# A change to a kernel

A Trainium2 kernel in raw Bass. Each change is traced through the code before it is run; then its result is given, and at the end why.

## The inputs

From the reference program:

~~~python
D_MODEL = 2048
BATCH = 1
SEQ = 256
DEPTH = 1
CHUNK = 64
PLE_DIM = 256
DN_HEADS = 16
DN_HEAD_DIM = 128
DN_WIDTH = DN_HEADS * DN_HEAD_DIM
SHORT_CONV = 4
CONV_CH = D_MODEL
CONV_KERNEL = 31
N_BRANCHES = 2
EPS = 1e-6
IN_SIZES = (3 * DN_WIDTH,
            DN_WIDTH,
            DN_HEADS,
            DN_HEADS,
            2 * CONV_CH,
            CONV_CH,
            N_BRANCHES * D_MODEL)
IN_COLS = sum(IN_SIZES)
N_HEADS = 16
QK_NOPE_DIM = 128
ROPE_DIM = 64
V_HEAD_DIM = 128
Q_LORA_RANK = 512
KV_LORA_RANK = 512
MLA_WIDTH = N_HEADS * V_HEAD_DIM
CONV_WIDTH = D_MODEL
CONV_K = 3
ROPE_THETA = 10000.0
RMS_EPS = 1e-6
BLOCK_Q = 128
IN_SPLIT = [
    Q_LORA_RANK,
    KV_LORA_RANK,
    ROPE_DIM,
    MLA_WIDTH,
    CONV_WIDTH,
    CONV_WIDTH,
    CONV_WIDTH,
    CONV_WIDTH,
    D_MODEL,
    D_MODEL,
]
IN_TOTAL = sum(IN_SPLIT)
_drawn_inputs = setup_inputs
def setup_inputs(seed=0):
    out = dict(first_inputs(seed))
    for name, value in second_inputs(seed + 1).items():
        if name != "x":
            out[name + "_2"] = value
    return out
def setup_inputs(seed=0):
    import zlib
    import numpy as np
    out = dict(_drawn_inputs(seed))
    spreads = {}
    factors = {'b_gate': 8.0,
     'b_dw': 2.892,
     'ln_b': 6.536,
     'pre_norm_g_2': 2.822,
     'q_a_norm_g_2': 8.0,
     'kv_a_norm_g_2': 8.0,
     'post_norm_g_2': 5.432}
    for name, (base, spread) in spreads.items():
        noise = np.random.default_rng([zlib.crc32(name.encode()), seed]).standard_normal(out[name].shape)
        drawn = base * np.exp(spread * noise) if base else spread * noise
        out[name] = __import__('jax').numpy.asarray(drawn.astype(out[name].dtype))
    for name, factor in factors.items():
        out[name] = (out[name] * factor).astype(out[name].dtype)
    return out
~~~

## The kernel

This version passes the check below. Parts that the changes do not touch are left out, as marked.

~~~python
from contextlib import ExitStack
import concourse.bass as bass
from concourse import mybir
ALU = mybir.AluOpType
ACT = mybir.ActivationFunctionType
AX = mybir.AxisListType
F32 = mybir.dt.float32
F32R = mybir.dt.float32r
I32 = mybir.dt.int32
P = 128
TOK = 256
TT = TOK // P
D = 2048
KT = D // P
NB = 512
NJ = D // NB
CT = NB // P
# ... lines 18 to 22 left out
LEAD = 3
LO_CREDIT = 2 * RAW
EPS = 1e-6
ROW_BYTES = 512
OWN_BYTES = 49 * 1024
HEADS, DK = 16, 128
# ... lines 29 to 73 left out
R_DW, R_BDW, R_LNG, R_LNB, R_GPRE, R_GPRE2, R_CW2, R_SC = 0, 31, 32, 33, 34, 35, 36, 40
N_ROWS = R_SC + 3 * SHORT
SQ_X, SQ_LN, SQ_MIX, SQ_PLE, SQ_PLE1, SQ_X2, SQ_OUT, SQ_OUT1 = range(1, 9)
RSTD_X, RSTD_LN, RSTD_MIX, RSTD_PLE, RSTD_PLE1, RSTD_X2, RSTD_QA, RSTD_KV, RSTD_OUT, RSTD_OUT1 = range(1, 11)
OP_HT, OP_X1, OP_H2, OP_LAT = 0, NJ, 2 * NJ, 3 * NJ
OP_M, OP_ATTN, OP_Y = 0, NJ, 2 * NJ
ROWS_X = TT
ROWS_PLE = ROWS_X + TT * NJ
# ... lines 82 to 90 stand in the diff
TR_GAINS, TR_NARROW, TR_ROWS = range(1, 4)
SMALL_DECAYS, SMALL_SUM, SMALL_MEAN, SMALL_RSTD, SMALL_P = range(1, 6)
ROW_SLOT = P // KT
# ... lines 94 to 110 left out
        self.kn, self.hn, self.bn = len(halves), sum(n for n, _ in halves), blocks
# ... lines 112 to 150 left out
def op_bank(base, j):
    return 2 * ((j + (base == OP_X1)) % 2)
class Chain:
    def __init__(self, eng, sem):
        self.eng, self.sem, self.n = eng, sem, 0
# ... lines 156 to 158 left out
    def wait(self, lag=0):
        if self.n > lag:
            self.eng.wait_ge(self.sem, self.n - lag)
    def link(self, ins):
        self.inc(ins)
        self.wait()
# ... lines 165 to 173 left out
def build_layer(nc, t, out):
    PH, HALVES = plan()
    ctx = ExitStack()
    sems = {}
    def sem(name):
        if name not in sems:
            sems[name] = ctx.enter_context(nc.semaphore(name))
        return sems[name]
    def sb(name, shape, dt=F32, stack=ctx):
        return stack.enter_context(nc.sbuf_tensor(name, shape, dt))
# ... lines 184 to 203 left out
    with ctx:
        ident = sb("ident", [P, P])
# ... lines 206 to 213 left out
        pc = sb("pc", [P, KT, N_ROWS])
        pc2 = sb("pc2", [P, N_ROWS2])
        lnh = sb("lnh", [P, KT, 2])
        neg_half = sb("neg_half", [P, 1])
# ... lines 218 to 225 left out
        stat = sb("stat", [P, 64])
# ... lines 227 to 299 left out
        with ExitStack() as st:
            s1 = lambda n, shape, dt=F32: sb(n, shape, dt, st)
            mix = s1("mix", [P, TT, D])
# ... lines 303 to 307 left out
            r2h, r2l = s1("r2h", [P, KT, TOK], F32R), s1("r2l", [P, KT, TOK], F32R)
# ... lines 309 to 336 left out
        with ExitStack() as st:
# ... lines 338 to 340 left out
            thz = s1("thz", [P, TT, NB])
            assert nc.sbuf_base <= own_end
        outst, x2r, gpost2 = thm, thc, gpost
# ... lines 344 to 348 left out
        acc = ctx.enter_context(nc.psum_tensor("acc", [P, 2, TT, NB], F32))
        X = ctx.enter_context(nc.psum_tensor("aux", [P, 4, NB], F32))
        landed = [sem(f"raw_landed{i}") for i in range(RAW)]
        hi_ready, lo_ready, w_used = sem("hi_ready"), sem("lo_ready"), sem("w_used")
        acc_free = [sem("acc0_free"), sem("acc1_free")]
        def used(ph, hl, i=0):
            return HL + ph.h0 + hl + 1 + i * ph.hn
        def freed(ph, bl, i=0):
            return 2 * ((ph.b0 + bl) // 2) + 2 + i * ph.bn
        block = ctx.enter_context(nc.Block())
        @block.sync
        def _(sp):
# ... lines 361 to 378 left out
            def place(r, n):
                slot, at = divmod(r * KT, P)
# ... lines 381 to 439 left out
            for x in range(TT):
                for j in range(NJ):
                    js = slice(j * NB, (j + 1) * NB)
                    sp.wait_ge(sem("out_ready"), NJ * x + j + 1)
                    sp.dma_start(tok(out[0])[:, x, js], outst[:, x, js]).then_inc(sem("out_done"), 16)
            sp.wait_ge(sem("out_done"), 16 * TT * NJ)
        @block.gpsimd
        def _(pool):
            c = Chain(pool, sem("pool_order"))
            g = nc.gpsimd
            c.link(g.memset(ident[:], 0.0))
            c.link(g.affine_select(out=ident[:], in_=ident[:], compare_op=ALU.not_equal, fill=1.0, base=0,
                                   pattern=[[-1, P]], channel_multiplier=1))
            pool.sem_inc(sem("mask_ready"), 1)
            c.link(g.memset(neg_half[:], -0.5))
            def rsqrt(dst, src, scale, ready, value, post=None, half=None, square=None):
                pool.wait_ge(ready, value)
                n = src.shape[-1]
                c.link(g.tensor_scalar(dst, src, scale, EPS, ALU.mult, ALU.add))
                c.link(g.tensor_tensor(dst, dst, neg_half[:, 0:1].to_broadcast([P, n]), ALU.pow))
                if post is not None:
                    c.link(g.tensor_scalar(dst, dst, post, None, ALU.mult))
                if half is not None:
# ... lines 463 to 468 stand in the diff
            pool.dma_start(inv_f[:], t["inv_freq"][0].partition_broadcast(P)).then_inc(sem("small_landed"), 16)
            with nc.allow_non_contiguous_dma(reason="256 positions"):
# ... lines 471 to 486 left out
            pool.sem_inc(sem("mask_ready"), 1)
# ... lines 488 to 506 left out
            pool.sem_inc(sem("mask_ready"), 1)
            def read_quarters(land, src, landed):
                for q in range(P // TURN):
                    pool.dma_start(land[q * TURN:(q + 1) * TURN].rearrange("p (m c) -> p m c", c=P),
                                   src[:, q * P:(q + 1) * P].rearrange("(m t) c -> t m c", t=TURN)).then_inc(landed, 16)
            def turn(src, land, n):
                pool.dma_start(tok(turn_dram), src).then_inc(sem("turn_out"), 16)
# ... lines 514 to 549 left out
            rsqrt(var[:], var[:], 1.0 / PARTS, sem("square_ready"), SQ_LN)
# ... lines 551 to 641 left out
            def load_gate(kind, j, n):
                src = gate_dram[kind, bass.ds(j, 1)].rearrange("a p n -> p (a n)")
                pool.dma_start(gth[n].rearrange("p t n -> p (t n)"), src).then_inc(sem(f"tile_landed{n}"), 16)
# ... lines 645 to 674 left out
            for j in range(NJ):
                if j >= 2:
                    pool.wait_ge(sem("op_ready"), j - 1)
# ... lines 678 to 685 stand in the diff
            c.link(g.memset(amask[:], 0.0))
            for at in (0, 2 * P):
                m = amask[:, at:at + P]
                c.link(g.affine_select(out=m, in_=m, compare_op=ALU.is_ge, fill=-1e30, base=0, pattern=[[-1, P]], channel_multiplier=1))
            pool.sem_inc(sem("mask_ready"), 1)
            rsqrt(stat[:, 48:50], stat[:, 44:46], 1.0 / LORA, acc_free[0], freed(PH["QA"], 0))
            rsqrt(stat[:, 50:52], stat[:, 46:48], 1.0 / LORA, acc_free[1], freed(PH["KVA"], 0))
            pool.sem_inc(sem("ost_free"), 1)
            pool.sem_inc(sem("ct_free"), 1)
# ... lines 695 to 703 left out
            for i in range(NJ):
# ... lines 705 to 709 left out
                pool.sem_inc(sem("ost_free"), 1)
                pool.wait_ge(acc_free[1], freed(PH["FC"], 5, i))
                turn(cg[:], turn_land, 2 * i + 1 + TURNS_FC)
                pool.wait_ge(acc_free[1], freed(PH["FC"], 7, i))
# ... lines 714 to 720 left out
                pool.sem_inc(sem("ct_free"), 1)
# ... lines 722 to 726 left out
            pool.dma_start(gpost2[:], t["post_norm_g_2"].partition_broadcast(P)).then_inc(sem("gains_landed"), 16)
            pool.wait_ge(sem("cT_out"), 32 * NJ)
            for q in range(NJ):
                reload(cT_dram, (r2h, r2l), PH["FZ"], 0, q)
            for j in range(NJ - 1):
                pool.wait_ge(sem("m_ready"), OP_Y + j + 1)
# ... lines 733 to 740 stand in the diff
            A = nc.scalar.activation
            def split(h, i=0, hn=0, kn=0):
# ... lines 743 to 746 left out
                act.wait_ge(w_used, h + 1 + i * hn)
                nc.scalar.copy(w_hi[:, h % HL, 0:n], raw[:, k % RAW, x * HALF:x * HALF + n]).then_inc(hi_ready, 1)
            def ahead(ph, hl, i=0):
                split(ph.h0 + hl + LEAD, i, ph.hn, ph.kn)
            def sig(ins, name, value):
                ins.then_inc(sem(name), 1)
                act.wait_ge(sem(name), value)
# ... lines 754 to 756 left out
            def x_scaled(q):
                A(xt[:, 0, q * NB:(q + 1) * NB], xt[:, 0, q * NB:(q + 1) * NB], ACT.Copy, scale=stat[:, 2:3]).then_inc(sem("xn0_ready"), 1)
            def stationary_hi(dst, kt, bank, scale_col, tr_sem, tr_value, hi_sem, hi_value):
                act.wait_ge(tr_sem, tr_value)
                c.inc(A(dst[:, kt], X[:, bank, 0:TOK], ACT.Copy, scale=scale_col[0]))
                sig(A(dst[:, kt + 1], X[:, bank, TOK:2 * TOK], ACT.Copy, scale=scale_col[1]), hi_sem, hi_value)
            def x_hi(m):
                stationary_hi(r1h, 2 * m, m % 4, [pc[:, 2 * m + q, R_GPRE:R_GPRE + 1] for q in range(2)],
                              sem("xT_tr"), m + 1, "op_hi", 2 * OP_HT + m + 1)
            act.wait_ge(sem("rstd_ready"), RSTD_X)
# ... lines 767 to 774 left out
            def decays_softplus():
# ... lines 776 to 780 left out
                act.sem_inc(sem("table_ready"), 1)
            def decays_exp():
# ... lines 783 to 786 left out
                act.sem_inc(sem("table_ready"), 1)
# ... lines 788 to 883 left out
            def own(ph, hl, i, first):
                for n, (evac, _, pad, (_, conv_end), silu, back) in enumerate(OWN_FIRST if first else OWN):
                    if hl == back + 1 and n < 2:
# ... lines 887 to 892 left out
                        squares = cy[:].rearrange("p h n -> p (h n)")
# ... lines 894 to 1064 left out
            def evac_square(dst, ssq, scratch, ph, bl, i, scale=lambda x: 1.0):
                s = (ph.b0 + bl) % 2
                act.wait_ge(w_used, used(ph, 8 * bl + 7, i))
                for x in range(TT):
                    c.link(A(dst(x), acc[:, s, x], ACT.Copy, scale=scale(x)))
                for x in range(TT):
                    A(scratch(x), dst(x), ACT.Square, accum_out=ssq(x)).then_inc(acc_free[s], 1)
                act.wait_ge(acc_free[s], freed(ph, bl, i))
# ... lines 1073 to 1086 left out
            def stationary_block(dst, j, base, scale=lambda kt: 1.0):
                act.wait_ge(sem("op_tr"), base - OP_X1 + j + 1)
                bank0 = op_bank(base, j)
                for q in range(2):
                    for a in range(2):
                        kt = CT * j + 2 * q + a
                        ins = A(dst[:, kt], X[:, bank0 + q, a * TOK:(a + 1) * TOK], ACT.Copy, scale=scale(kt))
                        if a == 0:
                            c.inc(ins)
                    sig(ins, "op_hi", 2 * (base + j) + q + 1)
            def projected(n):
                act.wait_ge(w_used, used(PH["PLEP"], 2 * n + 1))
# ... lines 1099 to 1101 left out
                for x in range(TT):
                    nc.scalar.copy(e[:, x, 2 * n * NB:(2 * n + 1) * NB], acc[:, n, x]).then_inc(acc_free[n], 1)
            ph = PH["PLEP"]
            for hl in range(ph.hn):
# ... lines 1106 to 1108 left out
                if hl == 3:
                    stationary_block(r1h, 0, OP_X1)
                    projected(1)
            ph = PH["PLEG"]
            def ple_gate(j):
                half_tanh(pth, j % 2, used(ph, 8 * j + 7), "tanh_ready")
            def ple_squares(j):
                act.wait_ge(sem("ple_gated"), j + 1)
                for x in range(TT):
                    sig(A(pth[:, x], e[:, x, j * NB:(j + 1) * NB], ACT.Square, accum_out=stat[:, 24 + NJ * x + j:25 + NJ * x + j]),
# ... lines 1119 to 1125 stand in the diff
                if at_block(hl, 0) is not None:
                    ple_gate(at_block(hl, 0))
# ... lines 1128 to 1172 stand in the diff
                        sig(A(pth[:, x], mix[:, x, j * NB:(j + 1) * NB], ACT.Square, accum_out=stat[:, 32 + NJ * x + j:33 + NJ * x + j]),
                            "row_sq", ROWS_PLE + 2 * j + x + 1)
            ahead(PH["KR"], 0)
            act.wait_ge(sem("once_landed"), LANDED_X2_OUT)
            act.wait_ge(sem("rstd_ready"), RSTD_X2)
            latent(PH["QA"], qa_t, 44)
            gain = lambda kt: pc2[:, kt:kt + 1]
            for hl in range(PH["KVA"].hn):
                ahead(PH["KVA"], hl)
                if hl == 4:
                    stationary_block(r1h, 0, OP_LAT, gain)
# ... lines 1184 to 1186 left out
            def heads_evac(dst, bl, i, n=NB):
                act.wait_ge(w_used, used(ph, 2 * bl + 1, i))
                for x in range(TT):
                    nc.scalar.copy(dst(x), acc[:, bl % 2, x, 0:n]).then_inc(acc_free[bl % 2], 1)
# ... lines 1191 to 1194 left out
            for i in range(ph.iters):
                for hl in range(ph.hn):
# ... lines 1197 to 1219 left out
                    if hl == 16:
                        act.wait_ge(w_used, used(ph, 15, i))
                        for x in range(TT):
                            A(cg[:, x], acc[:, 0, x], ACT.Copy, scale=rstd2(x)).then_inc(acc_free[0], 1)
# ... lines 1224 to 1235 left out
            def z_tanh2(j):
                if j:
                    act.wait_ge(acc_free[1 - j % 2], freed(PH["FZ"], j - 1))
# ... lines 1239 to 1254 left out
            for hl in range(ph.hn):
                ahead(ph, hl)
# ... lines 1257 to 1264 stand in the diff
                if hl == 2:
                    turned_hi(r1h, yT, NJ - 2, OP_Y, 2 * (NJ - 1))
                    merged_hi(r1h, NJ - 1, OP_Y, MTR_Y + 1)
# ... lines 1268 to 1280 stand in the diff
            V = nc.vector
            TC2 = TT * GH
            def sig(ins, name, value):
                ins.then_inc(sem(name), 1)
                dve.wait_ge(sem(name), value)
# ... lines 1286 to 1292 left out
            def ahead(ph, hl, i=0):
                split(ph.h0 + hl + LEAD, i, ph.hn)
# ... lines 1295 to 1308 left out
            def gated(dst, tanh, s, done, free):
                dve.wait_ge(w_used, done)
                for x in range(TT):
                    V.scalar_tensor_tensor(dst(x), tanh(x), 1.0, acc[:, s, x], ALU.add, ALU.mult).then_inc(acc_free[s], 1)
                dve.wait_ge(acc_free[s], free)
            dve.sem_inc(lo_ready, LO_CREDIT)
            c.inc(V.memset(upad[:, :, 0:TAPS - 1], 0.0))
            c.wait()
            dve.sem_inc(sem("conv_done"), 1)
# ... lines 1318 to 1323 left out
            sig(V.tensor_tensor(stat[:, 0:2], stat[:, 40:42], stat[:, 42:44], ALU.add), "square_ready", SQ_X)
# ... lines 1325 to 1367 left out
            dve.wait_ge(sem("rstd_ready"), RSTD_X)
# ... lines 1369 to 1553 left out
            def delta(hl, dv):
# ... lines 1555 to 1601 left out
                def v_silu(x):
                    dve.wait_ge(sem("cth_ready"), dv(3, 3))
                    at = slice(x * P, (x + 1) * P)
# ... lines 1605 to 1659 left out
                    sig(V.tensor_copy(var[:], X[:, 0:TT, TOK]), "square_ready", SQ_LN)
                if hl == 4:
                    dve.wait_ge(sem("rstd_ready"), RSTD_LN)
# ... lines 1663 to 1734 left out
            def mix_gain(j):
                js = slice(j * NB, (j + 1) * NB)
# ... lines 1737 to 1752 left out
            squares = lambda k: stat[:, k:k + TT * NJ].rearrange("p (t j) -> p t j", t=TT)
            dve.wait_ge(acc_free[1], freed(ph, NJ - 1))
            sig(V.tensor_reduce(stat[:, 4:6], squares(16), AX.X, ALU.add), "square_ready", SQ_MIX)
# ... lines 1756 to 1760 left out
            def residual(j):
                js = slice(j * NB, (j + 1) * NB)
                dve.wait_ge(sem(f"tile_landed{j % 2}"), 64 + 16 * (j // 2 + 1))
                c.inc(V.scalar_tensor_tensor(mix[:, 0, js], mix[:, 0, js], stat[:, 6:7], xres[:, j % 2, 0], ALU.mult, ALU.add))
                sig(V.scalar_tensor_tensor(mix[:, 1, js], mix[:, 1, js], stat[:, 7:8], xres[:, j % 2, 1], ALU.mult, ALU.add), "op_ready", j + 1)
# ... lines 1766 to 1768 left out
            for hl in range(ph.hn):
                ahead(ph, hl)
                if hl == 1:
                    dve.wait_ge(sem("rstd_ready"), RSTD_MIX)
# ... lines 1773 to 1778 left out
            def ple(j):
                js = slice(j * NB, (j + 1) * NB)
                dve.wait_ge(sem("tanh_ready"), TANH_PLE + j + 1)
                for x in range(TT):
                    V.scalar_tensor_tensor(e[:, x, js], pth[:, x], 1.0, e[:, x, js], ALU.add, ALU.mult).then_inc(acc_free[j % 2], 1)
                dve.wait_ge(acc_free[j % 2], freed(ph, j))
                dve.sem_inc(sem("ple_gated"), 1)
            gained = lambda j: e[:, :, j * NB:(j + 1) * NB] if j < NJ - 1 else xres[:, 0]
            def ple_gain(j):
# ... lines 1788 to 1794 stand in the diff
                if hl in (0, 1, 3):
                    x1_lo((hl + 3) // 2)
# ... lines 1797 to 1801 left out
            last = slice((NJ - 1) * NB, NJ * NB)
            def ple_last(x):
                if x == 0:
                    dve.wait_ge(sem("tile0_act"), TILE0_TANH)
                else:
                    dve.wait_ge(sem("tanh_ready"), TANH_PLE + NJ)
                V.scalar_tensor_tensor(e[:, x, last], pth[:, x], 1.0, e[:, x, last], ALU.add, ALU.mult).then_inc(acc_free[1], 1)
                dve.wait_ge(acc_free[1], freed(ph, NJ - 1) - (TT - 1) + x)
                dve.sem_inc(sem("tile0_dve") if x == 0 else sem("ple_gated"), 1)
            def last_gain(x):
# ... lines 1812 to 1856 stand in the diff
                c.inc(V.tensor_tensor(t1, x1, cos, ALU.mult))
                c.link(V.tensor_tensor(t2, x2, sin, ALU.mult))
# ... lines 1859 to 1861 left out
                c.link(V.tensor_tensor(dst[..., ROPE // 2:], t1, t2, ALU.add))
            def scaled(tile, at, rstd_value, value):
                dve.wait_ge(sem("rstd_ready"), rstd_value)
# ... lines 1865 to 1878 stand in the diff
            ahead(PH["KR"], 0)
            dve.wait_ge(sem("once_landed"), LANDED_X2_OUT)
            dve.wait_ge(w_used, used(PH["KR"], 0))
            sig(V.tensor_copy(krT[0:ROPE], X[0:ROPE, 3, 0:TOK]), "once_ready", ONCE_KR)
            for hl in range(PH["KVA"].hn):
                ahead(PH["KVA"], hl)
                if hl == 1:
                    dve.wait_ge(sem("kr_tr"), 1)
                    dve.wait_ge(sem("rstd_ready"), RSTD_X2)
# ... lines 1888 to 1903 left out
            def conv_branch(i):
                c.link(turned(zsT, turn_land, 2 * i + 2 + TURNS_FC))
                c.link(V.scalar_tensor_tensor(flat(c3), flat(zsT), 0.5, flat(c3), ALU.mult, ALU.mult))
                dve.sem_inc(sem("c_ready"), 1)
# ... lines 1908 to 1994 left out
            def gated_attn(j):
                js = slice(j * NB, (j + 1) * NB)
                gated(lambda x: thm[:, x, js], lambda x: thm[:, x, js], j % 2, used(PH["YM"], 8 * j + 7), freed(PH["YM"], j))
            def merge2(j):
                js = slice(j * NB, (j + 1) * NB)
# ... lines 2000 to 2019 left out
            def out_gain(j):
                js = slice(j * NB, (j + 1) * NB)
                dve.wait_ge(acc_free[j % 2], freed(PH["OUT"], j))
                c.link(V.tensor_tensor(outst[:, :, js], outst[:, :, js], rep(gpost2[:, js], TT), ALU.mult))
            dve.wait_ge(sem("gains_landed"), 48)
            for hl in range(ph.hn):
# ... lines 2026 to 2032 left out
                if hl == 2:
                    turned_lo(r1h, r1l, yT, NJ - 2, OP_Y)
# ... lines 2035 to 2058 stand in the diff
            r1, r2 = (r1h, r1l), (r2h, r2l)
            def gemm(ph, hl, i, ops, kt0, bl, start, stop, n=NB, off=0, kts=2):
                h, b = ph.h0 + hl, ph.b0 + bl
# ... lines 2062 to 2065 left out
                for k in range(kts):
                    at = slice(k * NB + off, k * NB + off + n)
                    for x in range(TT):
                        xs_ = slice(x * P, (x + 1) * P)
                        for m, (a, w) in enumerate(((ops[0], w_hi), (ops[0], w_lo), (ops[1], w_hi))):
                            ins = T.matmul(acc[:, s, x, 0:n], a[:, kt0 + k, xs_], w[:, h % HL, at],
                                           start=start and k == 0 and m == 0, stop=stop and k == kts - 1 and m == 2)
                ins.then_inc(w_used, 1)
# ... lines 2074 to 2076 left out
            def gemm_channels(ph, hl, i, ops, kt0, bl, start, stop):
# ... lines 2078 to 2082 left out
                for k in range(2):
                    for a in range(CT):
                        at = slice(k * NB + a * P, k * NB + (a + 1) * P)
# ... lines 2086 to 2088 left out
                ins.then_inc(w_used, 1)
            def half_tile(ph, hl, x, ops):
                bl, q = divmod(hl, 8)
                h, s = ph.h0 + hl, (ph.b0 + bl) % 2
                if x == 0:
                    pe.wait_ge(lo_ready, LO_CREDIT + h + 1)
                    if q == 0:
                        pe.wait_ge(acc_free[s], 2 * ((ph.b0 + bl) // 2))
                for k in range(2):
                    at = slice(k * NB, (k + 1) * NB)
                    for m, (a, w) in enumerate(((ops[0], w_hi), (ops[0], w_lo), (ops[1], w_hi))):
                        ins = T.matmul(acc[:, s, x], a[:, 2 * q + k, x * P:(x + 1) * P], w[:, h % HL, at],
                                       start=q == 0 and k == 0 and m == 0, stop=q == 7 and k == 1 and m == 2)
                if x == TT - 1:
                    ins.then_inc(w_used, 1)
                return ins
# ... lines 2105 to 2122 left out
            def cols(tile):
# ... lines 2124 to 2135 left out
                    pe.wait_ge(sem("op_lo"), 2 * OP_HT + m - 3)
# ... lines 2137 to 2147 left out
            def log_decays():
                pe.wait_ge(sem("mask_ready"), MASK_TRI)
                pe.wait_ge(sem("prep_ready"), PREP_GLOG)
                for x in range(TT):
                    T.matmul(X[:, 3, 64 + x * HEADS:64 + (x + 1) * HEADS], tri_incl[:], glog[:, x], start=True, stop=True)
                    T.matmul(X[:, 3, 96 + x * HEADS:96 + (x + 1) * HEADS], same[:], glog[:, x], start=True, stop=True)
                    for n in range(2):
                        at = 128 + (2 * x + n) * HEADS
# ... lines 2156 to 2164 left out
                pe.wait_ge(sem("op_lo"), 2 * OP_HT + hl + 1)
# ... lines 2166 to 2232 left out
            def delta(hl, dv, i=None):
# ... lines 2234 to 2266 left out
                if hl in (11, 13):
# ... lines 2268 to 2271 left out
                    for h in range(GH):
                        at = h * TOK + x * P
# ... lines 2274 to 2357 left out
            def merged_tr(tile, j, base):
                pe.wait_ge(sem("m_ready"), base + j + 1)
                channels_first(cols(tile), 0).then_inc(sem("m_tr"), 1)
# ... lines 2361 to 2377 left out
            def operand_tr(tile, base, j):
                pe.wait_ge(sem("op_ready"), base - OP_X1 + j + 1)
                if j >= 2:
                    pe.wait_ge(sem("op_lo"), 2 * (base + j - 1))
                channels_first(lambda x, a: tile[:, x, j * NB + a * P:j * NB + (a + 1) * P], op_bank(base, j)).then_inc(sem("op_tr"), 1)
            def x1_tr(j):
                if j < 2:
                    pe.wait_ge(acc_free[j], freed(PH["PLEP"], j))
# ... lines 2386 to 2388 left out
            for hl in range(ph.hn):
# ... lines 2390 to 2393 left out
                for s, dst in ((1, lambda x: X[:, op_bank(OP_X1, n) + x]), (0, lambda x: acc[:, n, x])):
                    for x in range(TT):
                        for m, (a, w) in enumerate(((pTh, w_hi), (pTh, w_lo), (pTl, w_hi))):
                            ins = T.matmul(dst(x), a[:, kt, x * P:(x + 1) * P], w[:, (ph.h0 + hl) % HL, s * NB:(s + 1) * NB],
                                           start=kt == 0 and m == 0, stop=kt == 1 and m == 2)
                ins.then_inc(w_used, 1)
# ... lines 2400 to 2438 stand in the diff
                model_half(ph, hl, 0, r2)
                if hl == 0:
                    pe.wait_ge(sem("once_ready"), ONCE_KR)
                    narrow_tr(krT[:], ROPE, 3).then_inc(sem("kr_tr"), 1)
                if hl == 2:
                    pe.wait_ge(sem("once_ready"), ONCE_KR_SCALED)
                    for x in range(TT):
                        ins = T.transpose(X[:, 3, x * P:(x + 1) * P], qr[:, x, 0:2].rearrange("p a n -> p (a n)"), ident[:])
                    ins.then_inc(sem("kr_tr"), 1)
                if hl == 3:
                    pe.wait_ge(sem("op_ready"), OP_LAT - OP_X1 + 1)
                    channels_first(cols(qa_t), 0).then_inc(sem("op_tr"), 1)
            ph = PH["FC"]
            for i in range(ph.iters):
                for hl in range(ph.hn):
                    if hl < 8:
                        if i == 0:
                            pe.wait_ge(sem("op_lo"), 2 * OP_LAT + (2 if hl < 4 else 4))
# ... lines 2457 to 2472 left out
                    if hl == 11:
                        pe.wait_ge(acc_free[0], freed(ph, 2, i))
# ... lines 2475 to 2485 left out
                    if hl == 23:
                        pe.wait_ge(sem("pT_ready"), i + 1)
                        pe.wait_ge(acc_free[1], freed(ph, 3, i))
# ... lines 2489 to 2494 left out
                    if hl == 2 and i == 0:
                        pe.wait_ge(sem("op_ready"), OP_LAT - OP_X1 + 2)
                        pe.wait_ge(sem("once_ready"), ONCE_KRT)
                        channels_first(cols(kva_t), 2).then_inc(sem("op_tr"), 1)
# ... lines 2499 to 2507 left out
            for hl in range(ph.hn):
                model_half(ph, hl, 0, r2)
# ... lines 2510 to 2518 left out
            for hl in range(ph.hn):
                if hl < 8:
# ... lines 2521 to 2534 stand in the diff
_INS = ["x", "p", "g_pre", "w_in", "b_gate", "w_conv_qkv", "a_log", "dt_bias", "g_dn_out", "w_dw", "b_dw", "ln_g", "ln_b",
        "w_br_a", "w_br_b", "w_out", "g_post", "w_ple_gate", "w_ple_proj", "g_ple", "positions_2", "pre_norm_g_2", "w_in_2",
        "q_a_norm_g_2", "w_q_b_2", "kv_a_norm_g_2", "w_kv_b_2", "conv_w_2", "w_o_mla_2", "w_o_conv_2", "w_out_2", "post_norm_g_2"]
def kernel(**inputs):
# ... lines 2539 to 2543 left out
    PERMUTED = [*[(name, 0, NJ - 1) for name in ("w_br_a", "w_br_b", "w_o_mla_2", "w_o_conv_2", "b_gate")], ("b_gate", D, NJ - 1),
                *[("w_in", C_GATE + at, NJ - 1) for at in (0, D)], *[("w_in_2", at, NJ - 1) for at in (C2_GM, C2_GC)],
# ... lines 2546 to 2548 left out
        for at in range(first, first + blocks * NB, NB):
# ... lines 2550 to 2563 left out
~~~

## The check

Each version is built for the chip and then run in the instruction-level simulator with its race detector on. The run must end, and the outputs must be finite and agree with the reference within bounds. A version can fail by a data race, a semaphore race, a deadlock, NaN or inf, wrong values, a read of memory that it has not written, or a refusal by the build. The simulator fills memory that was never written with NaN and refuses most reads of bytes that still belong to an earlier tile.

## Change 1, to the kernel above

~~~diff
--- before.py
+++ after.py
@@ -82,9 +82,11 @@
 TANH_ZB, TANH_Z, TANH_PLE, TANH_ZC, TANH_ZM = 0, NJ, 2 * NJ, 3 * NJ, 4 * NJ
 ONCE_TAPS, ONCE_RDIAG, ONCE_P_LO, ONCE_KR, ONCE_KR_SCALED, ONCE_KRT = range(1, 7)
 LANDED_P, LANDED_X2_OUT, LANDED_X2 = 16, 32, 48
-TILE0_DONE, TILE0_TR = range(1, 3)
-TILE0_TANH, TILE0_HI = 1, 1
-TILE0_GATED, TILE0_READY, TILE0_LO = 1, 2, 2
+SKEW = 4
+TILE0_DONE, TILE0_TR = 1, 2
+TILE0_TANH, TILE0_HI = 1, 2
+TILE0_GATED, TILE0_READY, TILE0_LO = 1, 2, 3
+OUT_SQ = 16
 MASK_IDENT, MASK_TRI, MASK_LVL, MASK_CAUSAL = range(1, 5)
 PREP_GPRE, PREP_NARROW, PREP_BA, PREP_PC, PREP_GLOG, PREP_KEND, PREP_ANGLE = range(1, 8)
 TABLE_SOFTPLUS, TABLE_EXP, TABLE_KEND, TABLE_SIN = range(1, 5)
@@ -463,6 +465,10 @@
                     c.inc(g.tensor_scalar(half, dst, 0.5, None, ALU.mult))
                     c.link(g.tensor_tensor(square, dst, dst, ALU.mult))
                 pool.sem_inc(sem("rstd_ready"), 1)
+            def inverse_root(dst, src, value):
+                pool.wait_ge(sem("square_ready"), value)
+                c.link(g.tensor_tensor(dst, src, neg_half[:, 0:1], ALU.pow))
+                pool.sem_inc(sem("rstd_ready"), 1)
             rsqrt(stat[:, 2:4], stat[:, 0:2], 1.0 / D, sem("square_ready"), SQ_X)
             pool.dma_start(ba_const[:, 0, :], t["a_log"][0].partition_broadcast(P)).then_inc(sem("small_landed"), 16)
             pool.dma_start(ba_const[:, 1, :], t["dt_bias"][0].partition_broadcast(P)).then_inc(sem("small_landed"), 16)
@@ -678,8 +684,8 @@
                 pool.dma_start(xres[:, j % 2], tok(t["x"][0])[:, :, j * NB:(j + 1) * NB]).then_inc(sem(f"tile_landed{j % 2}"), 16)
                 if j == 1:
                     rsqrt(stat[:, 6:8], stat[:, 4:6], 1.0 / D, sem("square_ready"), SQ_MIX)
-            rsqrt(stat[:, 10:11], stat[:, 8:9], 0.25 / D, sem("square_ready"), SQ_PLE)
-            rsqrt(stat[:, 11:12], stat[:, 9:10], 0.25 / D, sem("square_ready"), SQ_PLE1)
+            inverse_root(stat[:, 10:11], stat[:, 8:9], SQ_PLE)
+            inverse_root(stat[:, 11:12], stat[:, 9:10], SQ_PLE1)
             pool.wait_ge(sem("op_ready"), OP_H2 - OP_X1 + NJ)
             pool.dma_start(tok(x2_dram), mix[:]).then_inc(sem("once_landed"), 16)
             rsqrt(stat[:, 14:16], stat[:, 12:14], 1.0 / D, sem("square_ready"), SQ_X2, half=stat[:, 40:42], square=stat[:, 42:44])
@@ -733,8 +739,8 @@
                 turn(thz[:], oin[:, 0].rearrange("p t n -> p (t n)"), TURNS_YC + j + 1)
             pool.wait_ge(sem("m_ready"), OP_Y + NJ)
             pool.dma_start(x2r[:], tok(x2_dram)).then_inc(sem("once_landed"), 16)
-            rsqrt(stat[:, 62:63], stat[:, 60:61], 1.0 / D, sem("square_ready"), SQ_OUT)
-            rsqrt(stat[:, 63:64], stat[:, 61:62], 1.0 / D, sem("square_ready"), SQ_OUT1)
+            inverse_root(stat[:, 62:63], stat[:, 60:61], SQ_OUT)
+            inverse_root(stat[:, 63:64], stat[:, 61:62], SQ_OUT1)
         @block.scalar
         def _(act):
             c = Chain(act, sem("act_order"))
@@ -1119,7 +1125,7 @@
                         "row_sq", ROWS_X + 2 * j + x + 1)
             act.wait_ge(sem("p_hi"), 1)
             for hl in range(ph.hn):
-                if hl < ph.hn - 1:
+                if hl < ph.hn - LEAD:
                     ahead(ph, hl)
                 if hl in (0, 1, 3):
                     stationary_block(r1h, (hl + 3) // 2, OP_X1)
@@ -1128,45 +1134,54 @@
                 if at_block(hl, 1) is not None:
                     ple_squares(at_block(hl, 1))
             js = slice((NJ - 1) * NB, NJ * NB)
-            for x in range(TT):
+            def last_tanh(x):
                 if x == 0:
                     act.wait_ge(sem("tile0_pe"), TILE0_DONE)
                 else:
                     act.wait_ge(w_used, used(ph, ph.hn - 1))
                 A(pth[:, x], acc[:, 1, x], ACT.Tanh, scale=0.5).then_inc(sem("tile0_act") if x == 0 else sem("tanh_ready"), 1)
-            for x in range(TT):
+            def last_square(x):
                 if x == 0:
                     act.wait_ge(sem("tile0_dve"), TILE0_GATED)
                 else:
                     act.wait_ge(sem("ple_gated"), NJ)
                 sig(A(pth[:, x], e[:, x, js], ACT.Square, accum_out=stat[:, 27 + NJ * x:28 + NJ * x]), "row_sq", ROWS_PLE - TT + x + 1)
-            def first_hi(x):
+            def tile_hi(x, j):
                 if x == 0:
-                    act.wait_ge(sem("tile0_pe"), TILE0_TR)
+                    act.wait_ge(sem("tile0_pe"), TILE0_TR + j)
                 else:
-                    act.wait_ge(sem("op_tr"), OP_H2 - OP_X1 + 1)
-                for kt in range(CT):
-                    cols = slice(x * P, (x + 1) * P)
-                    ins = A(r2h[:, kt, cols], X[:, kt // 2, kt % 2 * TOK + x * P:kt % 2 * TOK + (x + 1) * P], ACT.Copy, scale=pc[:, kt, R_GPRE2:R_GPRE2 + 1])
-                    if kt % 2 == 0:
+                    act.wait_ge(sem("op_tr"), OP_H2 - OP_X1 + j + 1)
+                for a in range(CT):
+                    kt, at = CT * j + a, a % 2 * TOK + x * P
+                    ins = A(r2h[:, kt, x * P:(x + 1) * P], X[:, op_bank(OP_H2, j) + a // 2, at:at + P], ACT.Copy, scale=pc[:, kt, R_GPRE2:R_GPRE2 + 1])
+                    if a % 2 == 0:
                         c.inc(ins)
                     elif x == 0:
-                        sig(ins, "tile0_act", TILE0_TANH + kt // 2 + 1)
+                        sig(ins, "tile0_act", TILE0_HI + 2 * j + a // 2)
                     else:
-                        sig(ins, "op_hi", 2 * OP_H2 + kt // 2 + 1)
-            first_hi(0)
+                        sig(ins, "op_hi", 2 * (OP_H2 + j) + a // 2 + 1)
+            last_tanh(0)
+            last_square(0)
+            ahead(ph, ph.hn - 3)
+            ahead(ph, ph.hn - 2)
+            last_tanh(1)
+            tile_hi(0, 0)
+            last_square(1)
             ahead(ph, ph.hn - 1)
-            first_hi(1)
+            tile_hi(0, 1)
+            ahead(PH["QA"], 0)
+            tile_hi(1, 0)
+            tile_hi(1, 1)
             gain2 = lambda kt: pc[:, kt, R_GPRE2:R_GPRE2 + 1]
             rstd2 = lambda x: stat[:, 14 + x:15 + x]
             half_rstd2 = lambda x: stat[:, 40 + x:41 + x]
             def latent(ph, tile, at):
                 evac_square(lambda x: tile[:, x], lambda x: stat[:, at + x:at + x + 1],
                             lambda x: ost[:, x].rearrange("p h d -> p (h d)"), ph, 0, 0, rstd2)
-            for hl in range(PH["QA"].hn):
+            for hl in range(1, PH["QA"].hn):
                 ahead(PH["QA"], hl)
-                if hl in (0, 2, 3):
-                    stationary_block(r2h, max(1, hl), OP_H2, gain2)
+                if hl in (2, 4):
+                    stationary_block(r2h, 1 + hl // 2, OP_H2, gain2)
                 if 3 <= hl < 3 + NJ:
                     j = hl - 3
                     for x in range(TT):
@@ -1257,8 +1272,9 @@
                 if at_block(hl, 7) is not None and hl < ph.hn - 1:
                     turned_hi(r1h, yT, at_block(hl, 7), OP_Y, NJ - 1 + at_block(hl, 7) + 1)
             ph = PH["OUT"]
+            out_part = lambda x, j: stat[:, OUT_SQ + NJ * x + j:OUT_SQ + NJ * x + j + 1]
             def out_block(j):
-                evac_square(lambda x: outst[:, x, j * NB:(j + 1) * NB], lambda x: stat[:, 52 + NJ * x + j:53 + NJ * x + j],
+                evac_square(lambda x: outst[:, x, j * NB:(j + 1) * NB], lambda x: out_part(x, j),
                             lambda x: thz[:, x], ph, j, 0)
             for hl in range(ph.hn):
                 ahead(ph, hl)
@@ -1268,13 +1284,11 @@
                 if at_block(hl, 0) is not None:
                     out_block(at_block(hl, 0))
             for x in range(TT):
-                js = slice((NJ - 1) * NB, NJ * NB)
                 if x == 0:
                     act.wait_ge(sem("out_tile0"), 1)
                 else:
                     act.wait_ge(w_used, used(ph, ph.hn - 1))
-                c.link(nc.scalar.copy(outst[:, x, js], acc[:, 1, x]))
-                A(thz[:, x], outst[:, x, js], ACT.Square, accum_out=stat[:, 51 + NJ * (x + 1):52 + NJ * (x + 1)]).then_inc(acc_free[1], 1)
+                A(thz[:, x], acc[:, 1, x], ACT.Square, accum_out=out_part(x, NJ - 1)).then_inc(sem("out_sq"), 1)
         @block.vector
         def _(dve):
             c = Chain(dve, sem("dve_order"))
@@ -1788,7 +1802,7 @@
                 js = slice(j * NB, (j + 1) * NB)
                 c.link(V.tensor_tensor(gained(j), e[:, :, js], rep(gple[:, js], TT), ALU.mult))
             for hl in range(ph.hn):
-                if hl < ph.hn - 1:
+                if hl < ph.hn - LEAD:
                     ahead(ph, hl)
                 if hl < 2:
                     residual(hl + 2)
@@ -1812,45 +1826,53 @@
                 c.link(V.tensor_tensor(xres[:, 0, x], e[:, x, last], gple[:, last], ALU.mult))
             def row_sum(x):
                 dve.wait_ge(sem("row_sq"), ROWS_PLE - TT + x + 1)
-                sig(V.tensor_reduce(stat[:, 8 + x:9 + x], squares(24)[:, x:x + 1], AX.X, ALU.add), "square_ready", SQ_PLE + x)
+                total = stat[:, 8 + x:9 + x]
+                c.link(V.tensor_reduce(total, squares(24)[:, x:x + 1], AX.X, ALU.add))
+                sig(V.tensor_scalar(total, total, 0.25 / D, EPS, ALU.mult, ALU.add), "square_ready", SQ_PLE + x)
             def x2_part(x, j):
                 js = slice(j * NB, (j + 1) * NB)
                 return V.scalar_tensor_tensor(mix[:, x, js], gained(j)[:, x], stat[:, 10 + x:11 + x], mix[:, x, js], ALU.mult, ALU.add)
             def x2_block(j):
                 c.inc(x2_part(0, j))
                 sig(x2_part(1, j), "op_ready", OP_H2 - OP_X1 + j + 1)
-            def first_lo(x):
-                for kt in range(CT):
-                    if kt % 2 == 0:
+            def tile_lo(x, j):
+                for a in range(CT):
+                    if a % 2 == 0:
                         if x == 0:
-                            dve.wait_ge(sem("tile0_act"), TILE0_TANH + kt // 2 + 1)
+                            dve.wait_ge(sem("tile0_act"), TILE0_HI + 2 * j + a // 2)
                         else:
-                            dve.wait_ge(sem("op_hi"), 2 * OP_H2 + kt // 2 + 1)
-                    cols = slice(x * P, (x + 1) * P)
-                    ins = V.scalar_tensor_tensor(r2l[:, kt, cols], X[:, kt // 2, kt % 2 * TOK + x * P:kt % 2 * TOK + (x + 1) * P],
+                            dve.wait_ge(sem("op_hi"), 2 * (OP_H2 + j) + a // 2 + 1)
+                    kt, at, cols = CT * j + a, a % 2 * TOK + x * P, slice(x * P, (x + 1) * P)
+                    ins = V.scalar_tensor_tensor(r2l[:, kt, cols], X[:, op_bank(OP_H2, j) + a // 2, at:at + P],
                                                  pc[:, kt, R_GPRE2:R_GPRE2 + 1], r2h[:, kt, cols].bitcast(F32), ALU.mult, ALU.subtract)
-                    if kt % 2 == 0:
+                    if a % 2 == 0:
                         c.inc(ins)
                     elif x == 0:
-                        sig(ins, "tile0_dve", TILE0_LO + kt // 2 + 1)
+                        sig(ins, "tile0_dve", TILE0_LO + 3 * j + a // 2)
                     else:
-                        sig(ins, "op_lo", 2 * OP_H2 + kt // 2 + 1)
+                        sig(ins, "op_lo", 2 * (OP_H2 + j) + a // 2 + 1)
             def h2_lo(j):
                 lo_block(r2h, r2l, j, lambda kt: pc[:, kt, R_GPRE2:R_GPRE2 + 1], OP_H2)
             ple_last(0)
             last_gain(0)
             row_sum(0)
-            ple_last(1)
             dve.wait_ge(sem("rstd_ready"), RSTD_PLE)
             sig(x2_part(0, 0), "tile0_dve", TILE0_READY)
+            ahead(ph, ph.hn - 3)
+            tile_lo(0, 0)
+            ple_last(1)
+            sig(x2_part(0, 1), "tile0_dve", TILE0_READY + 3)
+            ahead(ph, ph.hn - 2)
             last_gain(1)
             row_sum(1)
-            first_lo(0)
+            tile_lo(0, 1)
+            ahead(ph, ph.hn - 1)
             dve.wait_ge(sem("rstd_ready"), RSTD_PLE1)
             sig(x2_part(1, 0), "op_ready", OP_H2 - OP_X1 + 1)
-            x2_block(1)
-            first_lo(1)
-            ahead(ph, ph.hn - 1)
+            sig(x2_part(1, 1), "op_ready", OP_H2 - OP_X1 + 2)
+            ahead(PH["QA"], 0)
+            tile_lo(1, 0)
+            tile_lo(1, 1)
             rstd2 = lambda x: stat[:, 14 + x:15 + x]
             rstd2_squared = lambda x: stat[:, 42 + x:43 + x]
             def rope(x1, x2, dst, cos, sin, t1, t2):
@@ -1865,14 +1887,13 @@
                 c.inc(V.tensor_scalar(tile[:, 0], tile[:, 0], stat[:, at:at + 1], None, ALU.mult))
                 sig(V.tensor_scalar(tile[:, 1], tile[:, 1], stat[:, at + 1:at + 2], None, ALU.mult), "op_ready", OP_LAT - OP_X1 + value)
             gain = lambda kt: pc2[:, kt:kt + 1]
-            for hl in range(PH["QA"].hn):
+            x2_block(2)
+            for hl in range(1, PH["QA"].hn):
                 ahead(PH["QA"], hl)
-                if hl == 0:
-                    h2_lo(1)
-                if hl < 2:
-                    x2_block(2 + hl)
-                if hl in (2, 3):
-                    h2_lo(hl)
+                if hl == 1:
+                    x2_block(3)
+                if hl in (2, 4):
+                    h2_lo(1 + hl // 2)
                 if hl == 7:
                     dve.wait_ge(sem("row_sq"), ROWS_PLE + TT * NJ)
                     sig(V.tensor_reduce(stat[:, 12:14], squares(32), AX.X, ALU.add), "square_ready", SQ_X2)
@@ -2035,24 +2056,22 @@
                     merged_lo(r1h, r1l, NJ - 1, OP_Y)
             def last_gain(x):
                 js = slice((NJ - 1) * NB, NJ * NB)
-                dve.wait_ge(acc_free[1], freed(ph, NJ - 1) - (TT - 1) + x)
-                sig(V.tensor_reduce(stat[:, 60 + x:61 + x], squares(52)[:, x:x + 1], AX.X, ALU.add), "square_ready", SQ_OUT + x)
-                c.link(V.tensor_tensor(outst[:, x, js], outst[:, x, js], gpost2[:, js], ALU.mult))
+                at, total = OUT_SQ + NJ * x, stat[:, 60 + x:61 + x]
+                dve.wait_ge(sem("out_sq"), x + 1)
+                c.link(V.tensor_reduce(total, stat[:, at:at + NJ], AX.X, ALU.add))
+                sig(V.tensor_scalar(total, total, 1.0 / D, EPS, ALU.mult, ALU.add), "square_ready", SQ_OUT + x)
+                c.link(V.tensor_tensor(outst[:, x, js], acc[:, 1, x], gpost2[:, js], ALU.mult))
             def finished(x, j):
                 js = slice(j * NB, (j + 1) * NB)
                 sig(V.scalar_tensor_tensor(outst[:, x, js], outst[:, x, js], stat[:, 62 + x:63 + x], x2r[:, x, js], ALU.mult, ALU.add),
                     "out_ready", NJ * x + j + 1)
-            last_gain(0)
-            dve.wait_ge(sem("rstd_ready"), RSTD_OUT)
+            dve.wait_ge(acc_free[0], freed(ph, NJ - 2))
             dve.wait_ge(sem("once_landed"), LANDED_X2)
-            for j in range(2):
-                finished(0, j)
-            last_gain(1)
-            for j in range(2, NJ):
-                finished(0, j)
-            dve.wait_ge(sem("rstd_ready"), RSTD_OUT1)
-            for j in range(NJ):
-                finished(1, j)
+            for x in range(TT):
+                last_gain(x)
+                dve.wait_ge(sem("rstd_ready"), RSTD_OUT + x)
+                for j in range(NJ):
+                    finished(x, j)
         @block.tensor
         def _(pe):
             T = nc.tensor
@@ -2400,39 +2419,46 @@
                 if hl == 2:
                     x1_tr(0)
             ph = PH["PLEG"]
-            for hl in range(ph.hn - 2):
+            for hl in range(ph.hn - SKEW):
                 if hl < 8:
                     pe.wait_ge(sem("op_lo"), 2 * OP_X1 + hl + 1)
                 model_half(ph, hl, 0, r1)
                 if hl in (0, 1, 3):
                     x1_tr((hl + 3) // 2)
             for x in range(TT):
-                for hl in (ph.hn - 2, ph.hn - 1):
+                for hl in range(ph.hn - SKEW, ph.hn):
                     ins = half_tile(ph, hl, x, r1)
                 if x == 0:
                     ins.then_inc(sem("tile0_pe"), 1)
-            def first_tr(x):
+            def tile_tr(x, j):
                 for a in range(CT):
-                    ins = T.transpose(X[:, a // 2, a % 2 * TOK + x * P:a % 2 * TOK + (x + 1) * P], mix[:, x, a * P:(a + 1) * P], ident[:])
+                    at = a % 2 * TOK + x * P
+                    ins = T.transpose(X[:, op_bank(OP_H2, j) + a // 2, at:at + P], mix[:, x, j * NB + a * P:j * NB + (a + 1) * P], ident[:])
                 return ins
             ph = PH["QA"]
             pe.wait_ge(sem("tile0_dve"), TILE0_READY)
-            first_tr(0).then_inc(sem("tile0_pe"), 1)
-            pe.wait_ge(sem("tile0_dve"), TILE0_LO + 1)
+            tile_tr(0, 0).then_inc(sem("tile0_pe"), 1)
+            pe.wait_ge(sem("tile0_dve"), TILE0_LO)
             half_tile(ph, 0, 0, r2)
-            pe.wait_ge(sem("op_ready"), OP_H2 - OP_X1 + 1)
-            first_tr(1).then_inc(sem("op_tr"), 1)
-            pe.wait_ge(sem("tile0_dve"), TILE0_LO + 2)
+            pe.wait_ge(sem("tile0_dve"), TILE0_READY + 3)
+            tile_tr(0, 1).then_inc(sem("tile0_pe"), 1)
             half_tile(ph, 1, 0, r2)
-            operand_tr(mix, OP_H2, 1)
-            for hl in range(2):
+            for hl in (2, 3):
+                pe.wait_ge(sem("tile0_dve"), TILE0_LO + 1 + hl)
+                half_tile(ph, hl, 0, r2)
+            for j in range(2):
+                pe.wait_ge(sem("op_ready"), OP_H2 - OP_X1 + j + 1)
+                tile_tr(1, j).then_inc(sem("op_tr"), 1)
+            for hl in range(SKEW):
                 pe.wait_ge(sem("op_lo"), 2 * OP_H2 + hl + 1)
                 half_tile(ph, hl, 1, r2)
-            for hl in range(2, ph.hn):
+                if hl == 1:
+                    operand_tr(mix, OP_H2, 2)
+            for hl in range(SKEW, ph.hn):
                 pe.wait_ge(sem("op_lo"), 2 * OP_H2 + hl + 1)
                 model_half(ph, hl, 0, r2)
-                if hl in (2, 3):
-                    operand_tr(mix, OP_H2, hl)
+                if hl == SKEW:
+                    operand_tr(mix, OP_H2, 3)
             narrow(PH["KR"], r2, ROPE, 3)
             ph = PH["KVA"]
             for hl in range(ph.hn):
@@ -2521,14 +2547,14 @@
                     pe.wait_ge(sem(f"operand_landed{hl // 2}"), 96)
                 model_half(ph, hl, 0, r2)
             ph = PH["OUT"]
-            for hl in range(ph.hn - 2):
+            for hl in range(ph.hn - SKEW):
                 if hl < 8:
                     pe.wait_ge(sem("m_lo"), 2 * OP_Y + hl + 1)
                 model_half(ph, hl, 0, r1)
                 if hl == 1:
                     merged_tr(thz, NJ - 1, OP_Y)
             for x in range(TT):
-                for hl in (ph.hn - 2, ph.hn - 1):
+                for hl in range(ph.hn - SKEW, ph.hn):
                     ins = half_tile(ph, hl, x, r1)
                 if x == 0:
                     ins.then_inc(sem("out_tile0"), 1)
~~~

### Trace

1. Hunks in order.
- Constants: `SKEW = 4`; `TILE0_HI` 2, `TILE0_LO` 3; `OUT_SQ = 16`.
- Pool: new `inverse_root` (pow only) for `stat` 10, 11, 62, 63.
- ACT PLEG: `ahead` stops at `hn - LEAD`; the tail is reordered; `tile_hi(x, j)` reads `X` banks 0–3 and writes `r2h`; the QA loop starts at 1.
- ACT OUT: squares move to `stat` 16–23; the last block is squared straight from `acc[:, 1, x]`, with new semaphore `out_sq`.
- DVE PLEG/QA: `row_sum` applies scale and EPS; `tile_lo(x, j)`; reordered tail.
- DVE OUT: `last_gain` waits on `out_sq` and reads `acc[:, 1, x]`.
- PE: the last four halves of PLEG and OUT are split by token tile; `tile_tr(x, j)`; QA halves 0–3 are split.

2. `tile0_dve` in DVE order: `ple_last(0)` 1; `x2_part(0,0)` 2; `tile_lo(0,0)` 3, 4; `x2_part(0,1)` 5 (`TILE0_READY + 3`); `tile_lo(0,1)` `3+3+a//2` = 6, 7. PE waits 2, 3, 5, then `TILE0_LO + 1 + hl` = 6, 7. QA half `hl` reads `kt = 2hl, 2hl+1`. Half 0 needs kt 0, 1 (count 3). Half 1 needs kt 2, 3 (count 4) and stands behind the wait for 5. Halves 2 and 3 need counts 6 and 7. All match.

3. `tile0_act`: tanh 1, `tile_hi(0,0)` 2, 3, `tile_hi(0,1)` 4, 5; DVE waits on the same formula. `tile0_pe`: 1 at tile 0 done, 2 and 3 after the transposes; ACT waits `2 + j`. `op_tr`, `op_hi` and `op_lo` keep their totals: j = 0, 1 through the tile functions, j = 2, 3 through the block functions, in ascending order.

4. Does the weight ring hold the skew? Let H be the global index after PLEG's last half. `ahead(ph, hl)` splits `h0 + hl + 3`. The loop ends at `hl = hn - 4`, which is half H−1, so all PLEG weights are covered. The tail's `ahead` calls split H, H+1, H+2, and `ahead(PH["QA"], 0)` splits H+3. `split` waits `w_used >= h + 1`, while `used = HL + h + 1` after half h, so split h needs half h−HL finished. PE runs tile 0 of H−4..H−1 before any of them increments `w_used`. That needs HL ≥ 4, since split H−1 then needs H−5, a whole half. The value of `HL` is in lines left out. With HL = 4 the ring holds exactly four halves.

5. Deadlock trace with HL = 4. ACT: `last_tanh(0)`, then `last_square(0)` needs DVE `ple_last(0)`, first in DVE's tail. Split H needs tile 1 of H−4, which PE runs with no further wait. `tile_hi(0,0)` needs `tile_tr(0,0)`, which needs `x2_part(0,0)`, which needs `RSTD_PLE` from pool after `row_sum(0)`. DVE `tile_lo(0,0)` then `ple_last(1)` need ACT's `tile_hi(0,0)` and `last_tanh(1)`, both before `last_square(1)`. PE half 1 needs `lo_ready` for H+1, given after count 5. ACT `tile_hi(0,1)` needs `tile_tr(0,1)`, behind half 0 only. PE half 2 needs the lo of H+2, given after `tile_lo(0,1)`. Half 3 needs the lo of H+3, given after `RSTD_PLE1`, which needs `row_sum(1)`, earlier on DVE. ACT's hi of H+3 precedes `tile_hi(1,0)`. The chain has no cycle.

6. QA loop with HL = 4. DVE `x2_block(2)` precedes `ahead(QA, 1)`, which needs half H, finished by PE `hl = 0`. PE `operand_tr(mix, OP_H2, 2)` waits `op_lo >= 2*(8+1) = 18` (`tile_lo(1,0)` gives 17, 18) and `op_ready` 7. ACT `hl = 2` splits H+5, needing H+1, then block 2. PE `hl = 4` waits `op_lo` 21 from `h2_lo(2)`, and the lo of H+4. `operand_tr(3)` waits 20. ACT `hl = 4` splits H+7, needing H+3, then block 3. Every wait is reachable.

7. PSUM banks of `X`. `op_bank(8, 0) = 0`, `op_bank(8, 1) = 2`. `tile_tr(0,1)` writes banks 2, 3 after count 5, while the readers at that time are on banks 0, 1. Who read banks 2, 3 earlier? The x1 blocks, closed by PLEG's `op_lo` waits. `tile_tr(1,0)` writes banks 0, 1 after count 4. `tile_tr(1,1)` writes banks 2, 3 after the wait for 7. ACT against DVE: `tile_lo` reads bank `op_bank(OP_H2, j) + a // 2` only after ACT's `sig` for that pair. ACT's `tile_hi(1, j)` follows `op_tr`, which follows count 7.

8. QA's `acc` slot. `half_tile` waits `acc_free[s]` at `q == 0`. PLEG's last block uses slot 1, so QA takes slot 0, which is other banks. Tile 0 and tile 1 each have their own bank and their own `start`.

9. Statistics. `row_sum`: the reduce is linked, then `total*0.25/D + EPS`, then `sig`. Pool waits `square_ready` and raises to −0.5 with `[P,1]` operands, all fp32 in SBUF. This equals the old `rsqrt`. `square_ready` and `rstd_ready` still get one increment each. `x2_part(1,1)` replaces `x2_block(1)`'s second half; `x2_part(0,1)` follows the `RSTD_PLE` wait. `last_square(0)` overwrites `pth[:, 0]` after `tile0_dve` 1. `last_tanh(1)` writes `pth[:, 1]` and `acc_free[1]` counts are untouched.

10. ACT squares at QA `hl = 3 + j` read `mix` block j for both tiles. j = 0, 1 follow `tile_hi(1, j)`, ordered through `op_tr`. j = 2 at `hl = 5` follows block 2 at `hl = 2`. j = 3 at `hl = 6` follows block 3 at `hl = 4`. They write `pth`, whose DVE reader `ple_last(1)` is behind the `ple_gated` wait.

11. OUT squares in `stat` 16–23. These columns held the mix squares, last read by the `SQ_MIX` reduce long before. Is `accum_out` an overwrite? The Trainium skill's page "ScalarE: Activation LUTs" names the accumulator output without settling reuse; the printed `stat[:, 40:42]` and the accumulator write to fresh columns are consistent with an overwrite. Tile 0 reads 16–19: column 19 via `out_sq` 1, column 18 via `acc_free[0] >= freed(ph, 2)`, columns 16, 17 earlier in ACT behind `act.wait_ge(acc_free[s], ...)`. Tile 1 reads 20–23 likewise.

12. Last OUT block. ACT reads `acc[:, 1, x]` and increments `out_sq`; DVE reads the same bank only after `out_sq >= x + 1`. While DVE reads tile 0's bank, PE writes and ACT reads tile 1's bank. The Trainium skill's page "PSUM — Partial Sum Buffer" allows one PSUM tensor input on VectorE, and `last_gain` has one. Is the write to `thz[:, x]` ordered after block 2's square into it? `evac_square` ends with the `acc_free` wait. The removed `acc_free[1]` increments have no printed waiter left; the old waiter was `last_gain`. Where `out_gain(2)` is called is in lines left out; it carries its own wait. `outst[:, x, last]` aliases `thm`, previously written by ACT; DVE is `thm`'s own earlier user and this write follows `out_sq`.

13. `finished(x, j)` increments `out_ready` 1–8 in order, after `RSTD_OUT + x` and `LANDED_X2`, which matches the store loop.

14. Weighing. No printed line shows a fault. The open risk is `HL`: below 4 the skew would deadlock, but `LEAD = 3` with the one deferred `ahead` of the earlier tail fits a ring of 4. The riskiest new access is DVE's read of `acc[:, 1, x]`, closed by `dve.wait_ge(sem("out_sq"), x + 1)`. The forecast is a pass.

Verdict before the run: it passes the check (chance of passing: 77 in 100).

### Result

The version passed the check. It also gave the right result on a Trainium2 chip.

## Why change 1 passed

A near version failed with a data race:

~~~text
PsumBankConflict: PSUM bank conflict (core 0): Activation READ(acc) and the earlier DVE READ(acc) both use PSUM bank 2, partitions 0-31, and nothing orders them: the earlier instruction is DVE instruction #2169 and engine Activation is only synchronized with DVE instructions through #2168.
Prior Instruction I-8614 : DVE TensorTensor wait:S[out_tile0]>=1 out=[dt.float32@thm_set+1536:[[4096, 128], [1, 512]]] in=[dt.float32@acc_set+1024:[[2048, 128], [1, 512]], dt.float32@gpost_set+1536:[[2048, 128], [1, 512]]] op=AluOpType.mult  update:S[dve_order]++1
[cut]
~~~

From that version to this one:

~~~diff
--- before.py
+++ after.py
@@ -2057,13 +2057,9 @@
             def last_gain(x):
                 js = slice((NJ - 1) * NB, NJ * NB)
-                if x == 0:
-                    dve.wait_ge(sem("out_tile0"), 1)
-                else:
-                    dve.wait_ge(w_used, used(ph, ph.hn - 1))
                 at, total = OUT_SQ + NJ * x, stat[:, 60 + x:61 + x]
-                c.link(V.tensor_tensor(outst[:, x, js], acc[:, 1, x], gpost2[:, js], ALU.mult))
                 dve.wait_ge(sem("out_sq"), x + 1)
                 c.link(V.tensor_reduce(total, stat[:, at:at + NJ], AX.X, ALU.add))
                 sig(V.tensor_scalar(total, total, 1.0 / D, EPS, ALU.mult, ALU.add), "square_ready", SQ_OUT + x)
+                c.link(V.tensor_tensor(outst[:, x, js], acc[:, 1, x], gpost2[:, js], ALU.mult))
             def finished(x, j):
                 js = slice(j * NB, (j + 1) * NB)
~~~

The weakest point is the last OUT block, where two engines now read one PSUM tile: ACT's `A(thz[:, x], acc[:, 1, x], ACT.Square, ...)` and DVE's `V.tensor_tensor(outst[:, x, js], acc[:, 1, x], gpost2[:, js], ALU.mult)`. Before the change only ACT read this tile; DVE worked on the SBUF copy.

The rule comes from the Trainium skill, "PSUM — Partial Sum Buffer": two engines must not touch one bank and quadrant at once, reads against reads included. The message applies the same rule.

`dve.wait_ge(sem("out_sq"), x + 1)` keeps it right. The Square itself increments `out_sq`, and DVE's multiply stands behind that wait, so ACT has finished with the bank first.

In the near version the multiply stood before that wait, for tile 0 behind `out_tile0` and for tile 1 behind `w_used`, on which ACT also waits. Both were ordered after the matmuls but not against each other. The message names this pair: I-8614 waits `S[out_tile0]>=1`, reads `acc_set+1024` and writes `thm_set+1536`. Offset 1024 = 2 × 512 is `acc[:, 1, 0]`, bank 2; 1536 = 3 × 512 is the last block of `outst`. The Activation read is likely the Square, the only printed ACT read of `acc[:, 1, 0]` behind `out_tile0`. The near version on a chip: not run; the skill page reports an error status and wrong reads for such a pair when the accesses overlap.

The trace in hindsight. Steps 12 and 14 decided it: they named DVE's read of `acc[:, 1, x]` and the `out_sq` wait.

Step 5 is false in "behind half 0 only": `tile_tr(0, 1)` also waits for `tile0_dve` to reach `TILE0_READY + 3` = 5, given after `ple_last(1)`. No cycle follows, since `last_tanh(1)` precedes `tile_hi(0, 1)`.

Steps 4, 5, 6 and 14 rested on `HL`, which is left out; step 8 inferred QA's slot; step 12 left the `out_gain` calls unseen. Step 11 guessed that `accum_out` overwrites the reused columns 16–23. The simulator pass and the chip run settle that the ring holds the skew and that those columns come out right; the value of `HL` stays unknown.

To carry over. A shared wait on the matmul orders neither reader against the other.
